# A change to a kernel

A Trainium2 kernel in raw Bass. Each change is traced through the code before it is run; then its result is given, and at the end why.

## The inputs

From the reference program:

~~~python
D_MODEL = 1024
BATCH = 1
SEQ = 2048
DEPTH = 1
DEC_BATCH = 1
DEC_SEQ = 32
PAST_LEN = 4096
CHUNK = 64
WINDOW = 128
WINDOW_CHUNKS = WINDOW // CHUNK
HEAD_DIM = 64
N_HEADS = D_MODEL // HEAD_DIM
N_KV_HEADS = max(1, N_HEADS // 8)
GROUP = N_HEADS // N_KV_HEADS
ATTN_WIDTH = N_HEADS * HEAD_DIM
KV_WIDTH = N_KV_HEADS * HEAD_DIM
CONV_CHANNELS = D_MODEL
CONV_WIDTH = 31
N_BRANCHES = 2
D_FF = ((8 * D_MODEL + 3 * 256 - 1) // (3 * 256)) * 256
N_BUCKETS = 32
MAX_DISTANCE = 128
EPS = 1e-6
NEG_INF = -1e30
IN_WIDTH = ATTN_WIDTH + 2 * KV_WIDTH + 2 * CONV_CHANNELS + N_BRANCHES * D_MODEL
kernel_name = "hybrid_swa_sink_conformer_conv_stream_step"
_drawn_inputs = setup_inputs
def setup_inputs(seed: int = 0) -> dict:
    key = jax.random.key(seed)
    ks = jax.random.split(key, 22)
    nrm = jax.random.normal
    f32 = jnp.float32
    return {
        "x_prompt": nrm(ks[0], (BATCH, SEQ, D_MODEL), f32),
        "x_sample": nrm(ks[1], (DEC_BATCH, DEC_SEQ, D_MODEL), f32),
        "cache_k": nrm(ks[2], (DEPTH, DEC_BATCH, WINDOW, N_KV_HEADS, HEAD_DIM), f32),
        "cache_v": nrm(ks[3], (DEPTH, DEC_BATCH, WINDOW, N_KV_HEADS, HEAD_DIM), f32),
        "state_conv": 0.5 * nrm(ks[4], (DEPTH, DEC_BATCH, CONV_WIDTH - 1, CONV_CHANNELS), f32),
        "rel_bias_table": 0.5 * nrm(ks[5], (N_BUCKETS, N_HEADS), f32),
        "attn_sink": 0.5 * nrm(ks[6], (DEPTH, N_HEADS), f32),
        "g_pre_mix": 1.0 + 0.1 * nrm(ks[7], (DEPTH, D_MODEL), f32),
        "w_in": nrm(ks[8], (DEPTH, D_MODEL, IN_WIDTH), f32) * D_MODEL ** -0.5,
        "w_dw": nrm(ks[9], (DEPTH, CONV_WIDTH, CONV_CHANNELS), f32) * CONV_WIDTH ** -0.5,
        "b_dw": 0.02 * nrm(ks[10], (DEPTH, CONV_CHANNELS), f32),
        "ln_g": 1.0 + 0.1 * nrm(ks[11], (DEPTH, CONV_CHANNELS), f32),
        "ln_b": 0.02 * nrm(ks[12], (DEPTH, CONV_CHANNELS), f32),
        "w_conv_out": nrm(ks[13], (DEPTH, CONV_CHANNELS, D_MODEL), f32) * CONV_CHANNELS ** -0.5,
        "w_out": nrm(ks[14], (DEPTH, D_MODEL, D_MODEL), f32) * D_MODEL ** -0.5,
        "g_post_mix": 1.0 + 0.1 * nrm(ks[15], (DEPTH, D_MODEL), f32),
        "g_pre_ffn": 1.0 + 0.1 * nrm(ks[16], (DEPTH, D_MODEL), f32),
        "w_ffn_gate": nrm(ks[17], (DEPTH, D_MODEL, D_FF), f32) * D_MODEL ** -0.5,
        "w_ffn_up": nrm(ks[18], (DEPTH, D_MODEL, D_FF), f32) * D_MODEL ** -0.5,
        "w_ffn_down": nrm(ks[19], (DEPTH, D_FF, D_MODEL), f32) * D_FF ** -0.5,
        "g_post_ffn": 1.0 + 0.1 * nrm(ks[20], (DEPTH, D_MODEL), f32),
    }
def setup_inputs(seed=0):
    import zlib
    import numpy as np
    out = dict(_drawn_inputs(seed))
    spreads = {}
    factors = {'attn_sink': 8.0, 'ln_b': 3.53}
    for name, (base, spread) in spreads.items():
        noise = np.random.default_rng([zlib.crc32(name.encode()), seed]).standard_normal(out[name].shape)
        drawn = base * np.exp(spread * noise) if base else spread * noise
        out[name] = __import__('jax').numpy.asarray(drawn.astype(out[name].dtype))
    for name, factor in factors.items():
        out[name] = (out[name] * factor).astype(out[name].dtype)
    return out
~~~

## The kernel

This version passes the check below. Parts that the changes do not touch are left out, as marked.

~~~python
from contextlib import ExitStack
import numpy as np
import concourse.bass as bass
from concourse import mybir
F32 = mybir.dt.float32
F32R = mybir.dt.float32r
ACT = mybir.ActivationFunctionType
ALU = mybir.AluOpType
P = 128
D = 1024
KT = D // P
HD = 64
NH = 16
FF = 2816
FT = FF // P
SEQ = 2048
S = 32
WIN = 128
TAPS = 31
HIST = TAPS - 1
T = 512
NB = SEQ // T
TX = T + S
UW = HIST + T + HIST + S
YW = UW - HIST
YS = T + HIST
WIN0 = TX - P
SR = P - S
NEG = -1e30
EPS = 1e-6
ND = 3 * P
KINDS = (["glu_b", "glu_a"] * KT + ["q"] * KT + ["k", "v"] + ["gate"] * 2 * KT + ["conv"] * KT
         + ["out"] * KT + ["ffn_gate", "ffn_up"] * FT + ["down"] * FT)
NS = len(KINDS)
S_Q = 2 * KT
S_K = S_Q + KT
S_A = S_K + 2
S_C = S_A + 2 * KT
S_W = S_C + KT
S_F = S_W + KT
S_D = S_F + 2 * FT
HALF_W = KT // 2
HALF_D = FT // 2
BY_ACT = ("glu_b", "q", "gate", "ffn_gate")
BY_DVE = ("glu_a", "k", "v", "conv", "ffn_up")
HI = 3
LO = 4
UNITS = 4 * (T // P)
def build(nc, x_prompt, x_sample, w_stream, w_dw, gains, sink, table, onehot, ident, g_post,
# ... lines 50 to 52 left out
    with ctx:
        base = (nc.sbuf_base + 31) // 32 * 32
        top = [base]
        def at(name, offset, shape, dt=F32):
            return nc.alloc_sbuf_tensor_at(name, shape, dt, offset=offset)
        def room(nbytes):
            o = top[0]
            top[0] += (nbytes + 31) // 32 * 32
            return o
# ... lines 62 to 87 left out
        R_g = room(2 * KT * TX * 4 + KT * TX * 4)
        gates = at("gates", R_g, [P, 2 * KT, TX])
        q = at("q", R_g + 2 * KT * TX * 4, [P, KT, TX])
        f = at("f", R_g, [P, FT, TX])
# ... lines 92 to 96 left out
        sq = [sq0, sq1]
        w_hi = at("w_hi", room(HI * D * 4), [P, HI, D], F32R)
        R_w = room(LO * D * 4)
        w_lo = at("w_lo", R_w, [P, LO, D], F32R)
# ... lines 101 to 114 left out
        ones = at("ones", room(P * 4), [P, P])
        dw = at("dw", room(KT * TAPS * 4), [P, KT, TAPS])
        gn = at("gn", room(5 * KT * 4), [P, 5, KT])
        sink_sb = at("sink_sb", room(NH * 4), [P, NH])
# ... lines 119 to 132 left out
        PS = ctx.enter_context(nc.psum_tensor("PS", [P, 8, T], F32))
        toep_dram = nc.dram_tensor("toep_dram", [P // 8, NH * ND], F32, kind="Internal").ap()
        hi_dram = nc.dram_tensor("hi_dram", [NS, P, D], F32, kind="Internal").ap()
        lo_dram = nc.dram_tensor("lo_dram", [NS, P, D], F32, kind="Internal").ap()
        def sem(name):
            return ctx.enter_context(nc.semaphore(name))
        raw_in = [sem(f"raw_in{i}") for i in range(LO)]
        hi_in = [sem(f"hi_in{i}") for i in range(HI)]
        lo_in = [sem(f"lo_in{i}") for i in range(LO)]
        hi_out = [sem(f"hi_out{i}") for i in range(HI)]
        lo_out = [sem(f"lo_out{i}") for i in range(LO)]
        w_hi_ok, w_lo_ok = sem("w_hi_ok"), sem("w_lo_ok")
        w_used = sem("w_used")
        z_act, z_dve = sem("z_act"), sem("z_dve")
# ... lines 147 to 162 left out
        conv_step, state_in = sem("conv_step"), sem("state_in")
        mu_done, yc_ok, sq_ok, var_acc, var_ok, std_ok = (sem("mu_done"), sem("yc_ok"), sem("sq_ok"),
                                                          sem("var_acc"), sem("var_ok"), sem("std_ok"))
        yn_ok, ahi_ok, afull_ok, alo_ok = sem("yn_ok"), sem("ahi_ok"), sem("afull_ok"), sem("alo_ok")
        sig_ok, ga_ok, m_ok, mhi_ok, mlo_ok = (sem("sig_ok"), sem("ga_ok"), sem("m_ok"),
                                               sem("mhi_ok"), sem("mlo_ok"))
        fhi_ok, flo_ok = sem("fhi_ok"), sem("flo_ok")
# ... lines 170 to 174 left out
        def ext(b):
            return b == NB - 1
        def tiles(b):
            return 5 if ext(b) else 4
        def units(b):
            return UNITS + 4 * ext(b)
        def G(b, s):
            return b * NS + s
        def by_act(b, s):
            return b * sum(k in BY_ACT for k in KINDS) + sum(k in BY_ACT for k in KINDS[:s + 1])
        def by_dve(b, s):
            return b * sum(k in BY_DVE for k in KINDS) + sum(k in BY_DVE for k in KINDS[:s + 1])
        def result_out(eng, b, s):
            if s < 0:
                return
            if KINDS[s] in BY_ACT:
                eng.wait_ge(z_act, by_act(b, s))
            elif KINDS[s] in BY_DVE:
                eng.wait_ge(z_dve, by_dve(b, s))
        def norm_tile(b, tt, second):
            n = 8 * b
            if second:
                return n + tiles(b) + tt
            return n + tt
        def first_norm(b, tt):
            return sum(tiles(bb) for bb in range(b)) + tt
        def out_tile(b, tt):
            return sum(tiles(bb) - 1 for bb in range(b)) + tt + 1
        def post_tile(b, tt, second):
            return 8 * b + tiles(b) * second + tt
        U0 = [UNITS * b for b in range(NB)]
        def groups(b):
            return [(0, TX // 2, 0), (TX // 2, TX // 2, 1)] if ext(b) else [(0, T, 0)]
        def cols(b):
            return TX if ext(b) else T
        def tail(b):
            return 3 if b else 1
        def half_steps(b):
            return 3 if b and not ext(b) else 2
        def zbank(b, s):
            if not ext(b):
                return 2 if s == S_F + 2 and half_steps(b) == 3 else s % 2
            return 0 if S_A <= s < S_C else 2 * (s % 2)
        def z(b, s):
            k = zbank(b, s)
            return PS[:, k:k + 2, 0:TX // 2] if ext(b) else PS[:, k:k + 1, 0:T]
        def over(b, t):
            return t.rearrange("p (a n) -> p a n", a=2 if ext(b) else 1)
        def tok0(b, tt):
            return WIN0 if tt == 4 else P * tt
        def rows(tt):
            return slice(SR, P) if tt == 4 else slice(0, P)
        def obank(b, half, tt, second):
            if ext(b):
                return ((3, 5, 2, 4, 6), (0, 1, 3, 5, 7))[half][tt]
            return 4 * half + tt if second else 2 * tt + half
        def stash_of(b, second):
            if ext(b):
                return ostash_d if second else ostash_w
            return x1[:, 4, :].rearrange("p (t n) -> p t n", t=2) if second else None
        def stashes(b, second):
            return 2 * b + 2 * ext(b) * second + 2
        def o_half(b, half, tt, second):
            if half == 0 and tt < 2 and stash_of(b, second) is not None:
                return stash_of(b, second)[rows(tt), tt, :]
            return PS[rows(tt), obank(b, half, tt, second), :]
        def pair(b, tt, second):
            if not second:
                k = 4 + 2 * (tt % 2) if b or tt != 2 else 2
                if b == 0 and tt == 3:
                    k = 4
                return k, k + 1
            if ext(b):
                k = 4 if tt == 4 else 2 * tt
                return k, k + 1
            return 2 * tt, 2 * tt + 1
        def turned(b, tt):
            k = pair(b, tt, 1)[0]
            return PS[:, k:k + 2, :].rearrange("p a (c t) -> p (a c) t", t=P)
        def first_in(ring, slot):
            return NS + (slot - NS) % ring
        def nth(g, ring):
            return (g - first_in(ring, g % ring)) // ring + 1
        def s0_at(s, b):
            if ext(b):
                return None, None, None
            n, k = tiles(b + 1), s - S_D
            start = k // 2 if k % 2 == 0 and k // 2 < n else None
            trans = (k - 1) // 2 if k % 2 == 1 and (k - 1) // 2 < n else None
            out = (k - 2) // 2 if k >= 2 and k % 2 == 0 and (k - 2) // 2 < n else None
            return start, trans, out
        def up_out(eng, b, kp):
            eng.wait_ge(z_dve, by_dve(b, S_F + 2 * (2 * kp + 1) + 1))
        def s0_loads(b, tt):
            n = norm_tile(b, tt, 0)
            return sum(norm_tile(bb, t, 0) <= n and norm_tile(bb, t, 0) % 2 == n % 2
                       for bb in range(1, b + 1) for t in range(tiles(bb)))
        def x_tile(b, tt, second):
            return xs[norm_tile(b, tt, second) % 2][:] if b or second else x0[:, tt, :]
        def conv_ops(s):
            return 7 if 4 <= s < S_A else 6 if S_A <= s < S_C else 0
        NCONV = KT * TAPS
        assert sum(conv_ops(s) for s in range(NS)) >= NCONV
        @block.sync
        def _(sp):
            def load_x(b, tt):
                n = norm_tile(b, tt, 0)
                if n >= 2:
                    sp.wait_ge(hlo_ok, n - 1)
                if tt == 4:
                    sp.dma_start(xs[n % 2][SR:P, :], x_sample).then_inc(xs_in[n % 2], 16)
                else:
                    r0 = b * T + tt * P
                    sp.dma_start(xs[n % 2][:], x_prompt[r0:r0 + P, :]).then_inc(xs_in[n % 2], 16)
            def load_raw(g):
                if g >= LO:
                    sp.wait_ge(w_used, g - LO + 1)
                    sp.wait_ge(lo_out[g % LO], 16 * (g // LO))
                sp.dma_start(w_raw[:, g % LO, :], w_stream[g]).then_inc(raw_in[g % LO], 16)
            def store_split(g):
                sp.wait_ge(w_hi_ok, g + 1)
                sp.dma_start(hi_dram[g], w_hi[:, g % HI, :].bitcast(F32)).then_inc(hi_out[g % HI], 16)
                sp.wait_ge(w_lo_ok, g + 1)
                sp.dma_start(lo_dram[g], w_lo[:, g % LO, :].bitcast(F32)).then_inc(lo_out[g % LO], 16)
            def load_hi(g):
                s = g % NS
                sp.wait_ge(w_used, g - HI + 1)
                if g < NS + HI:
                    sp.wait_ge(hi_out[g % HI], 16 * (g // HI))
                if g < 2 * NS:
                    sp.wait_ge(hi_out[s % HI], 16 * (s // HI + 1))
                sp.dma_start(w_hi[:, g % HI, :].bitcast(F32), hi_dram[s]).then_inc(hi_in[g % HI], 16)
            def load_lo(g):
                s = g % NS
                sp.wait_ge(w_used, g - LO + 1)
                if g < NS + LO:
                    sp.wait_ge(lo_out[g % LO], 16 * (g // LO))
                if g < 2 * NS:
                    sp.wait_ge(lo_out[s % LO], 16 * (s // LO + 1))
                sp.dma_start(w_lo[:, g % LO, :].bitcast(F32), lo_dram[s]).then_inc(lo_in[g % LO], 16)
            def weights_at(g):
                if g + LO - 1 < NS:
                    load_raw(g + LO - 1)
                if g + 2 < NS:
                    store_split(g + 2)
                if NS <= g + HI - 1 < NB * NS:
                    load_hi(g + HI - 1)
                if NS <= g + LO - 1 < NB * NS:
                    load_lo(g + LO - 1)
            def bias_from(first, count, shift, dst):
                for c in range(8):
                    src = bass.AP(toep_dram.tensor, P - 1 - c + shift + first,
                                  [[NH * ND - 8, P // 8], [ND, NH], [1, count]])
                    sp.dma_start(dst[c:P:8], src).then_inc(bias_in, 16)
            def store_y(b):
                m = post_tile(b, tiles(b) - 1, 1)
                sp.wait_ge(pn_ok, m + 1)
                sp.dma_start(y_prompt[b * T:(b + 1) * T, :].rearrange("(t p) d -> p t d", p=P),
                             x1[:, 0:4, :]).then_inc(y_out, 16)
                if ext(b):
                    sp.dma_start(y_sample, x1[SR:P, 4, :]).then_inc(y_out, 16)
            def load_x0(tt):
                sp.dma_start(x0[:, tt, :], x_prompt[tt * P:(tt + 1) * P, :]).then_inc(x0_in[tt], 16)
            load_x0(0)
            load_x0(1)
            load_raw(0)
            load_x0(2)
            load_x0(3)
            load_raw(1)
            load_raw(2)
            store_split(0)
            sp.wait_ge(toep_sb, 1)
            sp.dma_start(toep_dram.rearrange("p (h n) -> h p n", h=NH),
                         toep[:].unsqueeze(1).broadcast_to([NH, P // 8, ND])).then_inc(toep_out, 16)
            store_split(1)
            for b in range(NB):
# ... lines 351 to 387 left out
                    if not ext(b) and s >= S_D - 1:
                        k = s + 1 - S_D
                        if k % 2 == 0 and k // 2 < tiles(b + 1):
                            load_x(b + 1, k // 2)
            store_y(NB - 1)
            sp.wait_ge(y_out, 16 * (NB + 1))
            sp.wait_ge(win_out, 16 * 8)
        @block.gpsimd
        def _(pool):
            links = [0]
            def link(ins):
                links[0] += 1
                ins.then_inc(pool_chain, 1)
                pool.wait_ge(pool_chain, links[0])
            def inv_rms(b, tt, second):
                n = norm_tile(b, tt, second)
                c = n % 4
                pool.wait_ge(ss_ok, n + 1)
                if n >= 4:
                    pool.wait_ge(hs_ok, n - 3)
                link(nc.gpsimd.tensor_scalar(rstd[:, c:c + 1], ssq[:, c:c + 1], 1.0 / D, EPS,
                                             ALU.mult, ALU.add))
                nc.gpsimd.tensor_tensor(rstd[:, c:c + 1], rstd[:, c:c + 1], neghalf[:, c:c + 1],
                                        ALU.pow).then_inc(rs_ok, 1)
            def post_inv_rms(b, tt, second):
                m = post_tile(b, tt, second)
                c = tt
                pool.wait_ge(pss_ok, m + 1)
                if m > tt:
                    pool.wait_ge(pn_ok, m - tt)
                link(nc.gpsimd.tensor_tensor(prs[:, c, :], pss[:, tt, 0:1], pss[:, tt, 1:2], ALU.add))
                link(nc.gpsimd.tensor_scalar(prs[:, c, :], prs[:, c, :], 1.0 / D, EPS,
                                             ALU.mult, ALU.add))
                nc.gpsimd.tensor_tensor(prs[:, c, :], prs[:, c, :], neghalf[:, 0:1],
                                        ALU.pow).then_inc(prs_ok, 1)
            nc.gpsimd.memset(neghalf[:], -0.5).then_inc(setup_ok, 1)
            nc.gpsimd.memset(ones[:], 1.0 / D).then_inc(setup_ok, 1)
            nc.gpsimd.memset(u_hist[:], 0.0).then_inc(setup_ok, 1)
            nc.gpsimd.memset(v_hi[:].bitcast(F32), 0.0).then_inc(setup_ok, 1)
            nc.gpsimd.memset(v_lo[:].bitcast(F32), 0.0).then_inc(setup_ok, 1)
            nc.gpsimd.memset(k_hi[:, 0:P].bitcast(F32), 0.0).then_inc(setup_ok, 1)
            nc.gpsimd.memset(k_lo[:, 0:P].bitcast(F32), 0.0).then_inc(setup_ok, 1)
            nc.gpsimd.memset(pss[:], 1.0).then_inc(setup_ok, 1)
            pool.wait_ge(setup_ok, 8)
            for tt in range(4):
                inv_rms(0, tt, 0)
            for b in range(NB):
                for s in range(NS):
                    if s == S_C:
                        pool.wait_ge(sig_ok, 2 * b + 1)
                        pool.wait_ge(o_out, (U0[b] + units(b)) // 2)
                        for t in range(KT):
                            nc.gpsimd.tensor_tensor(gates[:, t, 0:cols(b)], gates[:, t, 0:cols(b)],
                                                    q[:, t, 0:cols(b)], ALU.mult).then_inc(ga_ok, 1)
                    if s == S_F - 1:
                        post_inv_rms(b, 0, 0)
                        for tt in range(1, tiles(b)):
                            post_inv_rms(b, tt, 0)
                            inv_rms(b, tt - 1, 1)
                        inv_rms(b, tiles(b) - 1, 1)
                    if s >= S_D:
                        start, _, _ = s0_at(s, b)
                        if start is not None:
                            inv_rms(b + 1, start, 0)
                for tt in range(tiles(b)):
                    post_inv_rms(b, tt, 1)
        @block.tensor
        def _(pe):
            def weights(g):
                if g < NS:
                    pe.wait_ge(w_hi_ok, g + 1)
                    pe.wait_ge(w_lo_ok, g + 1)
                else:
                    pe.wait_ge(hi_in[g % HI], 16 * nth(g, HI))
                    pe.wait_ge(lo_in[g % LO], 16 * nth(g, LO))
            def transpose_tile(b, tt, second):
                n = norm_tile(b, tt, second)
                pe.wait_ge(hs_ok, n + 1)
                if not second and b and tt >= 2:
                    pe.wait_ge(hf_ok, first_norm(b, tt) - 1)
                if not second and b == 0 and tt == 3:
                    pe.wait_ge(hf_ok, 1)
                if second and ext(b):
                    pe.wait_ge(pn_ok, post_tile(b, min(tt + 1, 4), 0) + 1)
                    if tt == 4:
                        pe.wait_ge(hlo_ok, norm_tile(b, 2, 1) + 1)
                banks = pair(b, tt, second)
                for c in range(KT):
                    last = nc.tensor.transpose(PS[:, banks[c // 4], (c % 4) * P:(c % 4 + 1) * P],
                                               x_tile(b, tt, second)[:, c * P:(c + 1) * P], ident_sb[:])
                last.then_inc(tr_done, 1)
            def feature_major(b, s, x_hi, x_lo, parts):
                g, k0 = G(b, s), zbank(b, s)
                weights(g)
                if ext(b) and S_A < s < S_C:
                    result_out(pe, b, s - 1)
                result_out(pe, b, s - 2)
                for k in range(KT):
                    if s == S_C:
                        pe.wait_ge(alo_ok, b * KT + k + 1)
                    hi, lo = (w[:, g % n, k * P:(k + 1) * P] for w, n in ((w_hi, HI), (w_lo, LO)))
                    for w, x, first, stop in ((hi, x_hi, True, False), (hi, x_lo, False, False),
                                              (lo, x_hi, False, True)):
                        for c0, n, off in parts:
                            last = nc.tensor.matmul(PS[:, k0 + off, 0:n], w, x[:, k, c0:c0 + n],
                                                    start=first and k == 0, stop=stop and k == KT - 1)
                last.then_inc(w_used, 1)
            def first_glu_steps():
                for c0, ready in ((0, 1), (T // 2, 3)):
                    pe.wait_ge(hlo_ok, ready + 1)
                    for s in range(2):
# ... lines 499 to 501 left out
                        for k in range(KT):
                            hi, lo = w_hi[:, s, k * P:(k + 1) * P], w_lo[:, s, k * P:(k + 1) * P]
                            for w, x, first, stop in ((hi, h_hi, True, False), (hi, h_lo, False, False),
                                                      (lo, h_hi, False, True)):
# ... lines 506 to 512 left out
            def first_ffn_steps(b, parts):
                for (c0, n, off, col), ready, turn_after in parts:
                    pe.wait_ge(hlo_ok, norm_tile(b, ready, 1) + 1)
                    for s in range(S_F, S_F + half_steps(b)):
# ... lines 517 to 519 left out
                        for k in range(KT):
                            hi, lo = (w[:, g % n, k * P:(k + 1) * P] for w, n in ((w_hi, HI), (w_lo, LO)))
                            for w, x, first, stop in ((hi, h_hi, True, False), (hi, h_lo, False, False),
                                                      (lo, h_hi, False, True)):
# ... lines 524 to 529 left out
            def token_products(b, s, s0, x_hi, x_lo, kts, n_half, kk, tt):
                g, half, i = G(b, s), (s - s0) // n_half, (s - s0) % n_half
                t0 = tok0(b, tt)
                out = PS[:, obank(b, half, tt, s0 == S_D), :]
                hi, lo = x_hi[:, kts[kk], t0:t0 + P], x_lo[:, kts[kk], t0:t0 + P]
                wk = [w[:, g % n, kk * T:(kk + 1) * T] for w, n in ((w_hi, HI), (w_lo, LO))]
                first, last_k = i == 0 and kk == 0, i == n_half - 1 and kk == 1
                if ext(b) and half == 1 and first and tt in (2, 3):
                    pe.wait_ge(stash_ok, stashes(b, s0 == S_D) - 3 + tt)
                nc.tensor.matmul(out, hi, wk[0], start=first, stop=False)
                nc.tensor.matmul(out, hi, wk[1], start=False, stop=False)
                return nc.tensor.matmul(out, lo, wk[0], start=False, stop=last_k)
            def token_major(b, s, s0, x_hi, x_lo, kts, n_half):
                weights(G(b, s))
                for kk in range(2):
                    for tt in range(tiles(b)):
                        last = token_products(b, s, s0, x_hi, x_lo, kts, n_half, kk, tt)
                last.then_inc(w_used, 1)
# ... lines 548 to 560 left out
            def values_of(b, s):
# ... lines 562 to 564 left out
                for tt in range(tiles(b)):
                    t0, out = tok0(b, tt), PS[:, k0 + tt // 4, (tt % 4) * P:(tt % 4 + 1) * P]
                    for k in range(KT):
                        hi, lo = h_hi[:, k, t0:t0 + P], h_lo[:, k, t0:t0 + P]
                        wk = [w[:, g % n, k * P:(k + 1) * P] for w, n in ((w_hi, HI), (w_lo, LO))]
                        nc.tensor.matmul(out, hi, wk[0], start=k == 0, stop=False)
                        nc.tensor.matmul(out, hi, wk[1], start=False, stop=False)
# ... lines 572 to 593 left out
            def transpose_probs(b, n):
                gu = U0[b] + n
                pe.wait_ge(p_ok, gu + 1)
                if gu:
                    pe.wait_ge(pt_lo_ok, gu)
                for kt in range(2):
                    for h in range(4):
                        last = nc.tensor.transpose(PS[:, 4 + kt, h * P:(h + 1) * P],
                                                   p[:, h, kt * P:(kt + 1) * P], ident_sb[:])
                last.then_inc(pt_done, 1)
# ... lines 604 to 642 left out
            for b in range(NB):
                ypieces = [(0, T, 0)] + ([(YS, S, 1)] if ext(b) else [])
                for s in range(NS):
# ... lines 646 to 676 left out
                    elif s < S_W:
                        if s == S_C:
                            channel_means(b, ypieces)
                            pe.wait_ge(ttr_done, 4 * (U0[b] + units(b)))
                            result_out(pe, b, S_C - 1)
                        feature_major(b, s, act_hi, act_lo, ypieces)
                    elif s < S_F:
                        i = (s - S_W) % HALF_W
                        pe.wait_ge(mlo_ok, b * KT + 2 * i + 2)
                        if s == S_W:
                            result_out(pe, b, S_W - 1)
                            if ext(b):
                                pe.wait_ge(var_ok, b + 1)
                        if s < S_F - tail(b):
                            token_major(b, s, S_W, h_hi, h_lo, (2 * i, 2 * i + 1), HALF_W)
                        elif s == S_F - 1:
                            out_tail(b)
                            for tt in range(3):
                                transpose_tile(b, tt, 1)
                            if ext(b):
                                first_ffn_steps(b, (((0, TX // 2, 0, 0), 2, {0: (3,), 1: (4,)}),
                                                    ((TX // 2, TX // 2, 1, 0), 4, {})))
                            else:
                                first_ffn_steps(b, (((0, T // 2, 0, 0), 1, {1: (3,)}),
                                                    ((T // 2, T // 2, 0, T // 2), 3, {})))
                    elif s < S_D:
                        if s >= S_F + half_steps(b):
                            feature_major(b, s, h_hi, h_lo, groups(b))
                    else:
                        dd = s - S_D
                        if s == S_D:
                            result_out(pe, b, S_D - 1)
                            result_out(pe, b, S_D - 2)
                        if dd == HALF_D and not ext(b):
                            pe.wait_ge(hf_ok, first_norm(b + 1, tiles(b + 1) - 1) + 1)
                        pe.wait_ge(flo_ok, b * FT + dd + 1)
                        token_major(b, s, S_D, f_hi[:, dd % 2], f_lo[:, dd % 2], (0, 1), HALF_D)
                        _, trans, _ = s0_at(s, b)
                        if trans is not None:
                            transpose_tile(b + 1, trans, 0)
        @block.scalar
        def _(act):
            A = nc.scalar.activation
            def split_hi(g):
                if g >= NS:
                    return
                if S_F <= g < S_D:
                    act.wait_ge(w_gain_ok, g - S_F + 1)
                else:
                    act.wait_ge(raw_in[g % LO], 16 * (g // LO + 1))
                if g >= HI:
                    act.wait_ge(w_used, g - HI + 1)
                    act.wait_ge(hi_out[g % HI], 16 * (g // HI))
                A(w_hi[:, g % HI, :], w_raw[:, g % LO, :], ACT.Copy).then_inc(w_hi_ok, 1)
            def sum_squares(b, tt, second, post_before=0):
                n, r = norm_tile(b, tt, second), rows(tt)
                if second:
                    act.wait_ge(pn_ok, post_tile(b, tt, 0) + 1)
                    src = x1[r, tt, :]
                else:
                    if b:
                        act.wait_ge(xs_in[n % 2], 16 * s0_loads(b, tt))
                    else:
                        act.wait_ge(x0_in[tt], 16)
                    if b and tt >= 2:
                        act.wait_ge(hf_ok, first_norm(b, tt) - 1)
                    src = x_tile(b, tt, 0)[r, :]
                if n >= 4:
                    act.wait_ge(rs_ok, n - 3)
                if second:
                    act.wait_ge(sq0_ok, post_tile(b, tiles(b) - 1, 0) + 1)
                    act.wait_ge(pss_ok, post_tile(b, post_before, 0))
                    act.wait_ge(ss_ok, n)
                    squares = tmp[r, :, 0:T]
                elif b == 0:
                    act.wait_ge(ss_ok, n)
                    squares = tmp[r, :, 0:T]
                else:
                    k = pair(b, tt, 0)[0]
                    squares = PS[r, k:k + 2, :]
                A(squares, src.rearrange("p (a n) -> p a n", a=2), ACT.Square, accum_out=ssq[r, n % 4:n % 4 + 1]).then_inc(ss_ok, 1)
            def normed_hi(b, tt, second):
                n = norm_tile(b, tt, second)
                t0, r0 = (T, SR) if tt == 4 else (P * tt, 0)
                if second:
                    act.wait_ge(tr_done, n + 1)
                    A(h_hi[:, :, t0:t0 + P - r0], turned(b, tt)[:, :, r0:P], ACT.Copy).then_inc(hhi_ok, 1)
                    return
                act.wait_ge(hf_ok, first_norm(b, tt) + 1)
                A(h_hi[:, :, t0:t0 + P - r0], x_tile(b, tt, second).rearrange("p (c t) -> p c t", c=KT)[:, :, r0:P],
                  ACT.Copy).then_inc(hhi_ok, 1)
            def first_squares(b, second):
                for tt in range(tiles(b)):
                    m, r = post_tile(b, tt, second), rows(tt)
                    if tt == 0:
                        if m:
                            act.wait_ge(prs_ok, m)
                        act.wait_ge(z_dve, by_dve(b, S_D - 1 if second else S_W - 1))
                        if stash_of(b, second) is not None:
                            act.wait_ge(stash_ok, stashes(b, second))
                    if m:
                        act.wait_ge(sq0_ok, m)
                    A(tmp[r, 0, 0:T], o_half(b, 0, tt, second), ACT.Square,
                      accum_out=pss[r, tt, 0:1]).then_inc(sq0_ok, 1)
            def post_squares(b, tt, second, norms_before=0):
                m, r = post_tile(b, tt, second), rows(tt)
                if m >= 1:
                    act.wait_ge(pss_ok, m)
                if norms_before:
# ... lines 786 to 793 left out
            def stash(b, second):
                for tt in range(2):
                    A(stash_of(b, second)[:, tt, :], PS[:, obank(b, 0, tt, second), :],
                      ACT.Copy).then_inc(stash_ok, 1)
            def query_hi(b, n):
                gu, tt, hh = U0[b] + n, n // 4, n // 2 % 2
                if gu:
                    act.wait_ge(qk_done, gu)
                act.wait_ge(z_act, by_act(b, S_K - 1))
                if tt == 4:
                    act.wait_ge(o_out, gu // 2 - 1)
                A(qs_hi[:], q[:, 4 * hh:4 * hh + 4, tok0(b, tt):tok0(b, tt) + P],
                  ACT.Copy).then_inc(qs_hi_ok, 1)
            def output(b, n):
                gu, tt, hh = U0[b] + n, n // 4, n // 2 % 2
                act.wait_ge(pv_done, gu + 1)
                act.wait_ge(qs_lo_ok, gu // 2 + 1)
                t0, r0 = (T, SR) if tt == 4 else (P * tt, 0)
                src = PS[:, 6 + gu // 2 % 2, :].rearrange("p (h t) -> p h t", h=4)
                A(q[:, 4 * hh:4 * hh + 4, t0:t0 + P - r0], src[:, :, r0:P], ACT.Copy).then_inc(o_out, 1)
            def probs_hi(b, n):
                gu = U0[b] + n
                act.wait_ge(pt_done, gu + 1)
                if gu:
                    act.wait_ge(pv_done, gu)
                A(pt_hi[:], PS[:, 4:6, :], ACT.Copy).then_inc(pt_hi_ok, 1)
            def exps(b, n):
                gu = U0[b] + n
                act.wait_ge(mx_ok, gu + 1)
                for h in range(4):
                    A(p[:, h, :], p[:, h, :], ACT.Exp, bias=nmx[:, h:h + 1], accum_out=lsum[:, h:h + 1])
                A(es, es_in, ACT.Exp).then_inc(exp_ok, 1)
            for dst, src in ((ident_sb, ident), (gn, gains), (table_sb, table), (onehot_sb, onehot),
                             (dw, w_dw), (sink_sb, sink)):
                act.dma_start(dst[:], src).then_inc(const_in, 16)
            act.dma_start(ckv[:, 0, :], cache_k).then_inc(const_in, 16)
# ... lines 830 to 847 left out
            for b in range(NB):
# ... lines 849 to 851 left out
                for s in range(NS):
                    split_hi(G(b, s) + 2)
                    r = s - 1
                    kind = KINDS[r] if r >= 0 else None
                    if kind in BY_ACT + ("k", "v"):
                        act.wait_ge(w_used, G(b, r) + 1)
# ... lines 858 to 874 left out
                    if kind == "gate":
                        A(over(b, gates[:, r - S_A, 0:c]), z(b, r), ACT.Copy).then_inc(z_act, 1)
                    if kind == "ffn_gate":
                        if r - S_F >= 4:
# ... lines 879 to 895 left out
                    if s == S_C:
# ... lines 897 to 902 left out
                        act.wait_ge(z_act, by_act(b, S_C - 1))
                        A(gates[:, 0:KT, 0:c], gates[:, 0:KT, 0:c], ACT.Sigmoid).then_inc(sig_ok, 1)
                        for k in range(KT):
                            act.wait_ge(yc_ok, b * KT + k + 1)
                            if k >= 2:
                                act.wait_ge(var_acc, b * KT + k - 1)
                            A(sq[k % 2][:, 0:yw], y[:, k, 0:yw], ACT.Square).then_inc(sq_ok, 1)
                        act.wait_ge(var_ok, b + 1)
                        for piece in pieces:
                            ins = A(rs_bc[:, piece], rs_bc[:, piece], ACT.Sqrt)
                        ins.then_inc(std_ok, 1)
                        A(gates[:, KT:2 * KT, 0:c], gates[:, KT:2 * KT, 0:c], ACT.Sigmoid).then_inc(sig_ok, 1)
                        for k in range(KT):
                            act.wait_ge(yn_ok, b * KT + k + 1)
# ... lines 917 to 919 left out
                    if kind == "conv":
                        t = r - S_C
                        act.wait_ge(m_ok, b * KT + t + 1)
                        A(h_hi[:, t, 0:c], gates[:, t, 0:c], ACT.Copy).then_inc(mhi_ok, 1)
                    if ext(b) and s == S_W + HALF_W:
                        act.wait_ge(w_used, G(b, s))
# ... lines 926 to 965 left out
                    if s >= S_D:
                        start, _, out = s0_at(s, b)
                        if out is not None:
                            normed_hi(b + 1, out, 0)
                        if start is not None:
                            sum_squares(b + 1, start, 0)
                act.wait_ge(w_used, G(b, NS - 1) + 1)
# ... lines 973 to 975 left out
        def _(dve):
            links = [0]
            def link(ins):
                links[0] += 1
                ins.then_inc(dve_chain, 1)
                dve.wait_ge(dve_chain, links[0])
            TT, STT = nc.vector.tensor_tensor, nc.vector.scalar_tensor_tensor
            def conv(b, first, count):
# ... lines 984 to 986 left out
                for o in range(first, min(first + count, NCONV)):
                    ct, k = 2 * (o // (2 * TAPS)) + o % 2, o % (2 * TAPS) // 2
                    out, src = y[:, ct, 0:n], u[:, ct, k:k + n]
                    if k == 0:
                        dve.wait_ge(z_dve, by_dve(b, 2 * ct + 1))
                        ins = nc.vector.tensor_scalar(out, src, dw[:, ct, 0:1], gn[:, 2, ct:ct + 1],
                                                      ALU.mult, ALU.add)
                    else:
                        dve.wait_ge(conv_step, b * NCONV + o - 1)
                        ins = STT(out, src, dw[:, ct, k:k + 1], out, ALU.mult, ALU.add)
                    ins.then_inc(conv_step, 1)
                return min(first + count, NCONV)
            def scale_rows(b, tt, second):
                n, r = norm_tile(b, tt, second), rows(tt)
                dve.wait_ge(rs_ok, n + 1)
                if second and tt < 2:
                    dve.wait_ge(hlo_ok, n - 1)
                elif second:
                    dve.wait_ge(tr_done, n - 1)
                src = x1[r, tt, :] if second else x_tile(b, tt, 0)[r, :]
                nc.vector.tensor_scalar(x_tile(b, tt, second)[r, :], src, rstd[r, n % 4:n % 4 + 1], None,
                                        ALU.mult).then_inc(hs_ok, 1)
            def gains_in(b, tt):
                n = norm_tile(b, tt, 0)
                dve.wait_ge(tr_done, n + 1)
                out = x_tile(b, tt, 0).rearrange("p (c t) -> p c t", c=KT)
                for k, bank in enumerate(pair(b, tt, 0)):
                    part = slice(4 * k, 4 * k + 4)
                    gain = gn[:, 0, part].unsqueeze(2).broadcast_to([P, 4, P])
                    ins = TT(out[:, part, :], PS[:, bank, :].rearrange("p (c t) -> p c t", c=4), gain, ALU.mult)
                ins.then_inc(hf_ok, 1)
            def normed_lo(b, tt, second):
                n = norm_tile(b, tt, second)
                t0, r0 = (T, SR) if tt == 4 else (P * tt, 0)
                dve.wait_ge(hhi_ok, n + 1)
                if second:
                    TT(h_lo[:, :, t0:t0 + P - r0], turned(b, tt)[:, :, r0:P],
                       h_hi[:, :, t0:t0 + P - r0].bitcast(F32), ALU.subtract).then_inc(hlo_ok, 1)
                    return
                TT(h_lo[:, :, t0:t0 + P - r0], x_tile(b, tt, second).rearrange("p (c t) -> p c t", c=KT)[:, :, r0:P],
                   h_hi[:, :, t0:t0 + P - r0].bitcast(F32), ALU.subtract).then_inc(hlo_ok, 1)
            def residual(b, tt, second):
# ... lines 1029 to 1034 left out
                for half in range(2):
                    ins = STT(o[half], o[half], prs[r, tt, :], gp[r, second, half * T:(half + 1) * T],
                              ALU.mult, ALU.mult)
                link(ins)
                for half in range(2):
# ... lines 1040 to 1042 left out
            def query_lo(b, n):
                gu, tt, hh = U0[b] + n, n // 4, n // 2 % 2
                dve.wait_ge(qs_hi_ok, gu // 2 + 1)
                TT(qs_lo[:], q[:, 4 * hh:4 * hh + 4, tok0(b, tt):tok0(b, tt) + P], qs_hi[:].bitcast(F32),
                   ALU.subtract).then_inc(qs_lo_ok, 1)
            def score_max(b, n):
# ... lines 1049 to 1058 left out
                dve.wait_ge(ttr_done, 4 * gu + 4)
                link(nc.vector.tensor_scalar(nmx, mx, -1.0, None, ALU.mult))
                head = KT * kv + 4 * hh
                TT(es_in, sink_sb[:, head:head + 4], nmx, ALU.add).then_inc(mx_ok, 1)
            def probs_lo(b, n):
                gu = U0[b] + n
                dve.wait_ge(pt_hi_ok, gu + 1)
                TT(pt_lo[:], PS[:, 4:6, :], pt_hi[:].bitcast(F32), ALU.subtract).then_inc(pt_lo_ok, 1)
            def denominator(b, n):
                gu = U0[b] + n
                dve.wait_ge(exp_ok, gu + 1)
                link(TT(lsum, lsum, es, ALU.add))
                link(nc.vector.reciprocal(rl, lsum))
                for h in range(4):
                    ins = nc.vector.tensor_scalar(p[:, h, :], p[:, h, :], rl[:, h:h + 1], None, ALU.mult)
                ins.then_inc(p_ok, 1)
            def gain_raw(g):
                if S_F <= g < S_D:
                    dve.wait_ge(raw_in[g % LO], 16 * (g // LO + 1))
                    w = w_raw[:, g % LO, :].rearrange("p (c n) -> p c n", c=KT)
                    TT(w, w, gn[:, 1, :].unsqueeze(2).broadcast_to([P, KT, P]), ALU.mult).then_inc(w_gain_ok, 1)
            def split_lo(g):
                if g >= NS:
                    return
                dve.wait_ge(w_hi_ok, g + 1)
                TT(w_lo[:, g % LO, :], w_raw[:, g % LO, :], w_hi[:, g % HI, :].bitcast(F32),
                   ALU.subtract).then_inc(w_lo_ok, 1)
            def masks(*parts):
                for part in parts:
                    link(nc.vector.memset(part, NEG))
# ... lines 1089 to 1107 left out
            for b in range(NB):
# ... lines 1109 to 1111 left out
                for s in range(NS):
# ... lines 1113 to 1115 left out
                    r = s - 1
                    kind = KINDS[r] if r >= 0 else None
                    if kind in BY_DVE:
                        dve.wait_ge(w_used, G(b, r) + 1)
                    if kind == "glu_a":
# ... lines 1121 to 1128 left out
                        if ext(b):
                            TT(u[:, ct, HIST:HIST + TX // 2], PS[:, k0, 0:TX // 2], sg[:, 0:TX // 2], ALU.mult)
                            TT(u[:, ct, HIST + TX // 2:HIST + T], PS[:, k0 + 1, 0:T - TX // 2],
                               sg[:, TX // 2:T], ALU.mult)
                            TT(u[:, ct, UW - S:UW], PS[:, k0 + 1, T - TX // 2:TX // 2], sg[:, T:TX],
                               ALU.mult).then_inc(z_dve, 1)
                        else:
                            TT(u[:, ct, HIST:HIST + T], PS[:, k0, :], sg[:, 0:T], ALU.mult).then_inc(z_dve, 1)
                    if kind == "k":
                        dve.wait_ge(kv_hi_ok, 2 * b + 1)
# ... lines 1139 to 1153 left out
                                    (kwin[:, 0, :], k_hi[:, T:T + P], k_lo[:, T:T + P]),
                                    (kwin[:, 1, :].rearrange("p (a d) -> p a d", a=2),
                                     v_hi[:, 4, 0:3:2, :], v_lo[:, 4, 0:3:2, :]),
                                    (kwin_s[:, 0, 0:S], k_hi[:, P + T:P + TX], k_lo[:, P + T:P + TX]),
                                    (kwin_s[SR:P, 1, :].rearrange("p (a d) -> p a d", a=2),
                                     v_hi[SR:P, 5, 0:3:2, :], v_lo[SR:P, 5, 0:3:2, :])):
                                TT(o, hi.bitcast(F32), lo.bitcast(F32), ALU.add).then_inc(win_ok, 1)
                    if s < S_A:
                        done = conv(b, done, conv_ops(s))
                    if S_A <= s < S_C:
                        i = s - S_A
                        for n in [i] if i < 15 else range(i, units(b)):
                            if n == 0:
                                query_lo(b, 0)
                            if b == 0 and n == 0:
                                dve.wait_ge(bias_in, 16 * 8)
                                masks(bias[:, :, 0:P], bias[0:P // 2, :, P + P // 2:2 * P])
                            if b == 0 and n == 4:
                                dve.wait_ge(bias_in, 16 * 16)
                                masks(bias[P // 2:P, :, 0:P // 2])
                            if n == 16:
                                dve.wait_ge(bias_in, 16 * 24)
                                masks(bias[:, :, P:2 * P - S])
                            score_max(b, n)
                            if n:
                                probs_lo(b, n - 1)
                            before = 2 if n <= 15 else 0
                            done = conv(b, done, before)
                            denominator(b, n)
                            if n % 2 == 1 and n + 1 < units(b):
                                query_lo(b, n + 1)
                            if n <= 15:
                                done = conv(b, done, conv_ops(s) - before)
                        if i == 15:
                            probs_lo(b, units(b) - 1)
                    if s == S_C:
                        assert done == NCONV
                        dve.wait_ge(conv_step, (b + 1) * NCONV)
                        nc.vector.tensor_copy(u_hist[:], u[:, :, T:T + HIST]).then_inc(u_saved, 1)
                        if ext(b):
                            nc.vector.tensor_copy(u_new[:], u[:, :, UW - HIST:UW]).then_inc(u_saved, 1)
                            dve.wait_ge(win_out, 16 * 6)
                        dve.wait_ge(mu_done, b + 1)
                        for k in range(KT):
                            for piece, off in pieces:
                                n = piece.stop - piece.start
                                ins = TT(y[:, k, piece], y[:, k, piece], PS[:, 4 + off, 0:n], ALU.subtract)
                            ins.then_inc(yc_ok, 1)
                        dve.wait_ge(var_acc, (b + 1) * KT)
                        for piece, off in pieces:
                            n = piece.stop - piece.start
                            ins = nc.vector.tensor_scalar(rs_bc[:, piece], PS[:, 6 + off, 0:n], EPS, None,
                                                          ALU.add)
                        ins.then_inc(var_ok, 1)
                        dve.wait_ge(std_ok, b + 1)
                        for piece, off in pieces:
                            link(nc.vector.reciprocal(rs_bc[:, piece], rs_bc[:, piece]))
                        yw = YW if ext(b) else T
                        for kk in range(KT + 2):
                            if kk < KT:
                                for piece, off in pieces:
                                    ins = TT(y[:, kk, piece], y[:, kk, piece], rs_bc[:, piece], ALU.mult)
                                ins.then_inc(yn_ok, 1)
                            if kk >= 2:
                                k = kk - 2
                                dve.wait_ge(afull_ok, b * KT + k + 1)
                                TT(act_lo[:, k, 0:yw], y[:, k, 0:yw], act_hi[:, k, 0:yw].bitcast(F32),
                                   ALU.subtract).then_inc(alo_ok, 1)
                    if kind == "conv":
                        t, k0 = r - S_C, zbank(b, r)
                        dve.wait_ge(sig_ok, 2 * b + 2)
                        if ext(b):
                            TT(gates[:, KT + t, T:TX], gates[:, KT + t, T:TX], PS[:, k0 + 1, 0:S], ALU.mult)
                        TT(gates[:, KT + t, 0:T], gates[:, KT + t, 0:T], PS[:, k0, :], ALU.mult).then_inc(z_dve, 1)
                        dve.wait_ge(z_dve, by_dve(b, r))
                        dve.wait_ge(ga_ok, b * KT + t + 1)
                        TT(gates[:, t, 0:c], gates[:, t, 0:c], gates[:, KT + t, 0:c], ALU.add).then_inc(m_ok, 1)
                        for tt in [t - 1] if 0 < t < KT - 1 else [t - 1, t] if t else []:
                            dve.wait_ge(mhi_ok, b * KT + tt + 1)
                            dve.wait_ge(m_ok, b * KT + tt + 1)
                            TT(h_lo[:, tt, 0:c], gates[:, tt, 0:c], h_hi[:, tt, 0:c].bitcast(F32),
                               ALU.subtract).then_inc(mlo_ok, 1)
                    if s == S_F - 1:
                        residual(b, 0, 0)
                        residual(b, 1, 0)
                        scale_rows(b, 0, 1)
                        residual(b, 2, 0)
                        scale_rows(b, 1, 1)
                        if ext(b):
                            residual(b, 3, 0)
                            scale_rows(b, 2, 1)
                            for tt in range(3):
                                normed_lo(b, tt, 1)
                            residual(b, 4, 0)
                            scale_rows(b, 3, 1)
                            scale_rows(b, 4, 1)
                            normed_lo(b, 3, 1)
                            normed_lo(b, 4, 1)
                        else:
                            normed_lo(b, 0, 1)
                            scale_rows(b, 2, 1)
                            normed_lo(b, 1, 1)
                            residual(b, 3, 0)
                            normed_lo(b, 2, 1)
                            scale_rows(b, 3, 1)
                            normed_lo(b, 3, 1)
                    if kind == "ffn_up":
                        j = (r - S_F) // 2
                        dve.wait_ge(z_act, by_act(b, r))
                        TT(over(b, f[:, j, 0:c]), z(b, r), over(b, tmp[:, j % 2, 0:c]), ALU.mult).then_inc(z_dve, 1)
                    if S_F <= s < S_D - 2:
                        split_lo(G(b, s) + 2)
# ... lines 1266 to 1272 left out
                    if s >= S_D:
                        start, _, out = s0_at(s, b)
                        if out is not None:
                            gains_in(b + 1, out)
                        if start is not None:
                            scale_rows(b + 1, start, 0)
                        if out is not None:
                            normed_lo(b + 1, out, 0)
                for tt in range(tiles(b)):
                    residual(b, tt, 1)
def _bucket_onehot():
    rel = np.arange(ND) - (2 * P - 1)
    half, exact = 16, 8
    n = np.abs(rel)
    nf = np.maximum(n, 1).astype(np.float32)
    large = exact + (np.log(nf / np.float32(exact)) / np.float32(np.log(128 / exact))
                     * np.float32(half - exact)).astype(np.int32)
    bucket = np.where(rel > 0, half, 0) + np.where(n < exact, n, np.minimum(large, half - 1))
    return (np.arange(32)[:, None] == bucket[None, :]).astype(np.float32)
def _steps(w_in, w_conv_out, w_out, w_gate, w_up, w_down):
    pairs = np.arange(D).reshape(2, KT, HD).transpose(1, 0, 2).reshape(D)
    def feature_tiles(w):
        k, n = w.shape
        return list(w.reshape(KT, P, n // P, P).transpose(2, 1, 0, 3).reshape(n // P, P, D))
    def half_tiles(w):
        k = w.shape[0] // (2 * P)
        return list(w.reshape(k, 2, P, 2, T).transpose(3, 0, 2, 1, 4).reshape(2 * k, P, D))
# ... lines 1300 to 1312 left out
_OUTS = [("y_prompt", (SEQ, D)), ("y_sample", (S, D)), ("k_win_p", (P, P)), ("v_win_p", (P, P)),
         ("conv_p", (P, KT, HIST)), ("k_win_s", (P, P)), ("v_win_s", (P, P)), ("conv_s", (P, KT, HIST))]
def kernel(x_prompt, x_sample, cache_k, cache_v, state_conv, rel_bias_table, attn_sink, g_pre_mix,
# ... lines 1316 to 1319 left out
    def by_channel(a):
        return np.asarray(a).reshape(KT, P).T
# ... lines 1322 to 1340 left out
    for name, a in ins.items():
        arrays[f"in_{name}"] = np.ascontiguousarray(a)
        args.append(nc.dram_tensor(f"in_{name}", a.shape, F32, kind="ExternalInput").ap())
    for name, shape in _OUTS:
        args.append(nc.dram_tensor(f"out_{name}", shape, F32, kind="ExternalOutput").ap())
# ... lines 1346 to 1354 left out
~~~

## The check

Each version is built for the chip and then run in the instruction-level simulator with its race detector on. The run must end, and the outputs must be finite and agree with the reference within bounds. A version can fail by a data race, a semaphore race, a deadlock, NaN or inf, wrong values, a read of memory that it has not written, or a refusal by the build. The simulator fills memory that was never written with NaN and refuses most reads of bytes that still belong to an earlier tile. The race detector takes semaphore waits and drains, with what follows from them, as order. Queue order serves between TensorE's matmuls and transposes, except in the row-tile case below; on another engine it does not order a compute instruction's write after an earlier compute instruction's read, whatever the distance. It also counts as data races, when nothing orders them, two engines on one PSUM bank and 32-partition quadrant, reads included; two matmuls from different row tiles of one tiling mode into one bank and quadrant; and two Pool instructions in which different Q7 cores both read or both write the same 16 partitions, the cores being counted from each operand's start partition. A wait on an engine's compute instruction covers its earlier compute instructions. Most reads of SBUF or PSUM bytes last written under another tensor's name are refused, padding included.

## Change 1, to the kernel above

~~~diff
--- before.py
+++ after.py
@@ -439,6 +439,8 @@
                         for t in range(KT):
                             nc.gpsimd.tensor_tensor(gates[:, t, 0:cols(b)], gates[:, t, 0:cols(b)],
                                                     q[:, t, 0:cols(b)], ALU.mult).then_inc(ga_ok, 1)
+                            pool.wait_ge(ga_ok, b * KT + t + 1)
+                            nc.gpsimd.tensor_scalar(gates[:, t, 0:T], gates[:, t, 0:T], dw[:, t, 0:1], None, ALU.mult).then_inc(ga_ok,1)
                     if s == S_F - 1:
                         post_inv_rms(b, 0, 0)
                         for tt in range(1, tiles(b)):
@@ -1205,6 +1207,8 @@
                             ins = nc.vector.tensor_scalar(rs_bc[:, piece], PS[:, 6 + off, 0:n], EPS, None,
                                                           ALU.add)
                         ins.then_inc(var_ok, 1)
+                        dve.wait_ge(var_ok, b + 1)
+                        pass
                         dve.wait_ge(std_ok, b + 1)
                         for piece, off in pieces:
                             link(nc.vector.reciprocal(rs_bc[:, piece], rs_bc[:, piece]))
~~~

### Trace

1. The diff has two hunks.
 - Hunk 1, Pool, `s == S_C`, inside `for t in range(KT)`: adds `pool.wait_ge(ga_ok, b * KT + t + 1)` and an in-place `tensor_scalar` on `gates[:, t, 0:T]` with pointer scalar `dw[:, t, 0:1]`, op mult, incrementing `ga_ok` by 1.
 - Hunk 2, DVE, `s == S_C`: adds `dve.wait_ge(var_ok, b + 1)` after the `var_ok` increment, then `pass`.

2. Operand legality of hunk 1. `gates` is `[P, 2 * KT, TX]` F32 in SBUF, and the slice is [128, 512]. `dw` is `[P, KT, TAPS]` F32 in SBUF, so `dw[:, t, 0:1]` is [128, 1]. Pool already runs `tensor_scalar` with immediates in `inv_rms`, and DVE uses `dw[:, ct, 0:1]` as a pointer scalar. No PSUM operand appears. `dw` is written by an ACT-issued DMA counted on `const_in`. Pool's printed lines hold no wait on `const_in`, but Pool waits on `sig_ok` and `o_out` first. Does that chain cover the load? `o_out` descends from transposes with `ident_sb` and from DVE work; DVE's conv reads `dw` before Pool gets here, and any `const_in` wait stands in unprinted lines. This closes only as far as those lines show.

3. Counts on `ga_ok`, b = 0. Before the change each t gave one increment, 8 per block, 32 in all. Now each t gives two, 16 per block. The waits still use `b * KT + t + 1`.
 - t = 0: TT brings `ga_ok` to 1; the Pool wait is for 1, so it blocks until the TT is complete. The scalar brings 2.
 - t = 1: TT issued, no wait ahead of it; Pool waits for 2. The scalar of t = 0 alone supplies 2. Program order does not make the wait cover the TT of t = 1.
 - t = 7: Pool waits for 8; by then earlier instructions can have supplied up to 14.
 The wait therefore covers its own TT only at t = 0 of block 0. For b = 1, t = 0, the wait is for 9 while `ga_ok` already stands at 16.

4. Does Pool's missing wait matter between TT and tensor_scalar? Both work on the same partitions, so each Q7 core takes its own 16 partitions in both. The Trainium skill's GPSIMD page says only that partitions written by a different core need the wait, though the check does not exempt a same-engine read after write by queue order on Pool in its stated rules. That is one possible race.

5. The DVE consumer, kind "conv", r = S_C + t: `dve.wait_ge(ga_ok, b * KT + t + 1)` followed by `TT(gates[:, t, 0:c], gates[:, t, 0:c], gates[:, KT + t, 0:c], ALU.add)`. For b = 0, t = 0 it waits for 1, which the first TT meets. The scalar on `gates[:, 0, 0:512]` comes after that value and is unordered with the DVE add, which reads and writes the same bytes. For t = 1 it waits for 2, met by the scalar of t = 0, while the TT of t = 1 need not be finished. No other printed wait ties DVE to Pool's scalar.

6. Does timing rescue step 5? The DVE add sits after the whole layer-norm section and the conv matmuls, so Pool has probably ended by then. The race detector takes waits and drains as order, not time. Could another chain carry it? Pool's next signals are `prs_ok` and `rs_ok` from `s == S_F - 1`, later than these adds. The `sig_ok` and `z_dve` waits come from ACT and DVE. Nothing printed orders the scalar before the add, so the pair stays unordered.

7. Values. Suppose the accesses happen in program order: the attention branch is sigmoid × q × `dw[:, t, 0]`, a tap of scale 31^-0.5 ≈ 0.18 with random sign. `m_ok` data then feeds `h_hi`, `h_lo` and the output projection. The wrong factor changes the mixer's output, so the values would also be wrong; this is met only at the end comparison.

8. Semaphore view. Waits on `ga_ok` are met by increments of Pool alone, on one queue, so the increments are not from rival engines. Nothing clears `ga_ok`. Each added Pool wait needs no more than the increments queued before it, and the DVE waits need no more than before the change, so nothing hangs.

9. Hunk 2. `ins.then_inc(var_ok, 1)` is issued once per block on DVE, so `var_ok` reaches b + 1 and DVE waits for its own earlier instruction. ACT waits for the same value, then does Sqrt and raises `std_ok`; DVE then waits on `std_ok`. No cycle is formed, and the increment is queued before the wait. The hunk is harmless and redundant.

10. Weighing. The unordered pair of step 5 is met on every schedule, in block 0, during the run; the wrong values of step 7 would show only after the run ends. A semaphore race is less fitting, since one engine supplies all increments. The forecast is a data race on `gates[:, 0, 0:T]` between Pool's `tensor_scalar` and DVE's add, or earlier between Pool's own pair at t ≥ 1.

Verdict before the run: it fails with a data race (chance of passing: 2 in 100).

### Result

The version failed with a data race.

~~~text
RaceCondition: Single-core race (core 0)
READ(gates_68) without proper synchronization with prior op WRITE(gates_68) which is Pool instruction #24, but this READ is only synchronized with Pool instructions through #23.
Prior Instruction I-2842 :  PL TensorTensor out=[dt.float32@gates_68_set+544:[[8704, 128], [1, 512]]] in=[dt.float32@gates_68_set+544:[[8704, 128], [1, 512]], dt.float32@q_69_set+544:[[4352, 128], [1, 512]]] op=AluOpType.mult  update:S[ga_ok]++1
Current Instruction I-2844 :  PL TensorScalarPtr wait:S[ga_ok]>=2 out=[dt.float32@gates_68_set+544:[[8704, 128], [1, 512]]] in=[dt.float32@gates_68_set+544:[[8704, 128], [1, 512]], dt.float32@dw_90_set+31:[[248, 128], [1, 1]]] op0=AluOpType.mult reverse0=False op1=AluOpType.bypass reverse1=False apply_transpose=False is_tensor_scalar_addr=False is_scalar_tensor_tensor=False is_tensor_tensor_scan=False negate_second_output=False  update:S[ga_ok]++1
~~~

## Why change 1 failed

Another version passed the same check. Against the failing version:

~~~diff
--- before.py
+++ after.py
@@ -292,8 +292,6 @@
                     sp.wait_ge(lo_out[g % LO], 16 * (g // LO))
                 sp.dma_start(w_raw[:, g % LO, :], w_stream[g]).then_inc(raw_in[g % LO], 16)
             def store_split(g):
-                sp.wait_ge(w_hi_ok, g + 1)
-                sp.dma_start(hi_dram[g], w_hi[:, g % HI, :].bitcast(F32)).then_inc(hi_out[g % HI], 16)
                 sp.wait_ge(w_lo_ok, g + 1)
                 sp.dma_start(lo_dram[g], w_lo[:, g % LO, :].bitcast(F32)).then_inc(lo_out[g % LO], 16)
             def load_hi(g):
@@ -439,8 +437,6 @@
                         for t in range(KT):
                             nc.gpsimd.tensor_tensor(gates[:, t, 0:cols(b)], gates[:, t, 0:cols(b)],
                                                     q[:, t, 0:cols(b)], ALU.mult).then_inc(ga_ok, 1)
-                            pool.wait_ge(ga_ok, b * KT + t + 1)
-                            nc.gpsimd.tensor_scalar(gates[:, t, 0:T], gates[:, t, 0:T], dw[:, t, 0:1], None, ALU.mult).then_inc(ga_ok,1)
                     if s == S_F - 1:
                         post_inv_rms(b, 0, 0)
                         for tt in range(1, tiles(b)):
@@ -730,6 +726,8 @@
                     act.wait_ge(w_used, g - HI + 1)
                     act.wait_ge(hi_out[g % HI], 16 * (g // HI))
                 A(w_hi[:, g % HI, :], w_raw[:, g % LO, :], ACT.Copy).then_inc(w_hi_ok, 1)
+                act.wait_ge(w_hi_ok, g + 1)
+                act.dma_start(hi_dram[g], w_hi[:, g % HI, :].bitcast(F32)).then_inc(hi_out[g % HI], 16)
             def sum_squares(b, tt, second, post_before=0):
                 n, r = norm_tile(b, tt, second), rows(tt)
                 if second:
@@ -1207,8 +1205,6 @@
                             ins = nc.vector.tensor_scalar(rs_bc[:, piece], PS[:, 6 + off, 0:n], EPS, None,
                                                           ALU.add)
                         ins.then_inc(var_ok, 1)
-                        dve.wait_ge(var_ok, b + 1)
-                        pass
                         dve.wait_ge(std_ok, b + 1)
                         for piece, off in pieces:
                             link(nc.vector.reciprocal(rs_bc[:, piece], rs_bc[:, piece]))
~~~

The loop now gives `ga_ok` two increments per `t`, one from the `tensor_tensor` and one from the `tensor_scalar`, while the added `pool.wait_ge(ga_ok, b * KT + t + 1)` counts one.

The message shows offset +544, which is one row of `TX` = 544, so `t` = 1 and `b` = 0. I-2844 waits for `ga_ok` >= 2. The `t` = 0 pair alone supplies those two. The wait therefore reaches only Pool instruction #23, which by the count is the `t` = 0 `tensor_scalar`. The read is of #24, I-2842, the `t` = 1 product. At `t` = 0 the wait for 1 did cover its producer.

The deciding rule is the check's: waits and drains order accesses, and Pool queue order does not order a read after a write.

Hunk 2 of the second diff removes the added wait and the `tensor_scalar`. That is a cure: one increment per `t` again matches the DVE wait on `ga_ok`.

On a chip the reported pair is unclear. Both operands start at partition 0, so each core rereads its own 16 partitions, and the Trainium skill's GPSIMD page warns only of different cores. The unordered DVE add is a real cross-engine gap, likely hidden by time. The extra `dw` factor would give wrong values in any case (not run).

The trace in hindsight. Step 3 decided it: the `t` = 1 wait for 2 can be met by the `t` = 0 pair. Step 4 then named the Pool pair that the message reports.

Step 4 is true but too weak in "That is one possible race": the check reports it at `t` = 1, with certainty once the wait reaches only #23. Step 10 put the DVE add of `gates[:, 0, 0:T]` first, but the reported pair is Pool's own on `gates[:, 1, 0:T]`; its closing "or earlier" clause was the right one.

The DVE pair of step 5 and the wrong values of step 7 were not run to a message. The passing version has neither, since the `tensor_scalar` is gone. Step 2 rested on unprinted lines for `const_in`.

To carry over. When an instruction inside a counted loop is given an increment on an existing semaphore, recount every wait on that semaphore, on its own engine and on the consumer, at the second trip as well as the first.
